# A change to a kernel

A Trainium2 kernel in raw Bass. Each change is traced through the code before it is run; then its result is given, and at the end why.

## The inputs

From the reference program:

~~~python
D_MODEL = 1024
BATCH = 1
SEQ = 256
DEPTH = 2
MEM_LEN = 256
A_HEADS = 4
A_HEAD_DIM = 64
A_WIDTH = A_HEADS * A_HEAD_DIM
CHUNK = 128
MLA_HEADS = 8
MLA_NOPE = 64
MLA_ROPE = 32
MLA_V = 64
Q_LORA = 256
KV_LORA = 128
MLA_WIDTH = MLA_HEADS * MLA_V
Q_BLOCK = 128
ROPE_BASE = 10000.0
C_WIDTH = 256
CONV_W = 3
D_WIDTH = 256
POOL_WINDOWS = (2, 4, 8, 16)
D_GROUP = D_WIDTH // len(POOL_WINDOWS)
MIX_WIDTH = A_WIDTH + MLA_WIDTH + C_WIDTH + D_WIDTH
P_A = 2 * A_WIDTH
P_B = Q_LORA + KV_LORA + MLA_ROPE
P_C = 3 * C_WIDTH
P_D = D_WIDTH
P_IN = P_A + P_B + P_C + P_D
X_HEADS = 4
X_HEAD_DIM = D_MODEL // X_HEADS
N_EXPERTS = 16
N_GROUPS = 4
EXPERTS_PER_GROUP = N_EXPERTS // N_GROUPS
TOP_K = 2
D_FF_EXPERT = 256
ALPHA = (2 * DEPTH) ** 0.25
BETA = (8 * DEPTH) ** -0.25
EPS = 1e-6
kernel_name = "hybrid_headgroup_deepnorm_moe_trunk"
~~~

The reference program's inputs, by name, type and shape:

~~~text
x: float32 [1, 256, 1024]
mem: float32 [1, 256, 1024]
positions: int32 [1, 256]
w_in: float32 [2, 1024, 1952]
gmlp_v_norm_g: float32 [2, 256]
gmlp_w_s: float32 [2, 4, 128, 128]
gmlp_b_s: float32 [2, 4, 128]
mla_q_norm_g: float32 [2, 256]
mla_w_uq: float32 [2, 256, 768]
mla_kv_norm_g: float32 [2, 128]
mla_w_ukv: float32 [2, 128, 1024]
conv_w: float32 [2, 3, 256]
pool_w: float32 [2, 4, 64, 64]
pool_scale: float32 [2, 256]
w_out: float32 [2, 1280, 1024]
ln1_g: float32 [2, 1024]
ln1_b: float32 [2, 1024]
xattn_wq: float32 [2, 1024, 1024]
xattn_wk: float32 [2, 1024, 1024]
xattn_wv: float32 [2, 1024, 1024]
xattn_wo: float32 [2, 1024, 1024]
ln2_g: float32 [2, 1024]
ln2_b: float32 [2, 1024]
router_w: float32 [1024, 16]
router_b: float32 [16]
moe_w_gate: float32 [2, 16, 1024, 256]
moe_w_up: float32 [2, 16, 1024, 256]
moe_w_down: float32 [2, 16, 256, 1024]
ln3_g: float32 [2, 1024]
ln3_b: float32 [2, 1024]
~~~

## The kernel

This version passes the check below. Parts that the changes do not touch are left out, as marked.

~~~python
from contextlib import ExitStack
import numpy as np
import concourse.bass as bass
from concourse import mybir
F32 = mybir.dt.float32
F32R = mybir.dt.float32r
BF16 = mybir.dt.bfloat16
I32 = mybir.dt.int32
ALU = mybir.AluOpType
ACT = mybir.ActivationFunctionType
AX_X = mybir.AxisListType.X
P = 128
# ... lines 13 to 21 left out
EPS = 1e-6
# ... lines 23 to 32 left out
RAW_SLOTS = 6
# ... lines 34 to 44 left out
U_Q = U_V + 4
U_O = U_Q + 4
U_MOE = U_O + 4
# ... lines 48 to 73 left out
def hybrid_trunk_kernel(nc, x, mem, positions, w_in, gmlp_v_norm_g, gmlp_w_s, gmlp_b_s, mla_q_norm_g,
# ... lines 75 to 77 left out
    _, SEQ, D = x.shape
    DEPTH = w_in.shape[0]
    E = router_w.shape[1]
    T = SEQ // P
    DC = D // P
# ... lines 83 to 93 left out
    SLOT = [u % RAW_SLOTS for u in range(U_MOE)] + [m % RING for m in range(3 * E)]
    SPLIT_AT = [u % SPLIT_SLOTS for u in range(U_O + 2)] + [SPLIT_SLOTS, U_O % SPLIT_SLOTS]
    USERS = [[u for u in range(UNITS) if SLOT[u] == k] for k in range(RING)]
    JOBS = ring_jobs()
# ... lines 98 to 100 left out
    ACT_LAYER = sum(by == "act" for _, by in JOBS)
    DVE_LAYER = sum(by == "dve" for _, by in JOBS)
    MISC_LAYER = sum(n not in unit_jobs for n, _ in JOBS)
    PRO = 1
    def emptied(name, l):
        i = INDEX[name]
        by = JOBS[i][1]
        n = sum(b == by for _, b in JOBS[:i + 1])
        return (l * ACT_LAYER + n) if by == "act" else (l * DVE_LAYER + n + PRO)
    def misc_done(name, l):
        return l * MISC_LAYER + sum(n not in unit_jobs for n, _ in JOBS[:INDEX[name] + 1]) + PRO
    def used(u, l):
# ... lines 113 to 124 stand in the diff
    with ExitStack() as ctx:
        def sb(name, shape, dt=F32):
            return ctx.enter_context(nc.sbuf_tensor(name, shape, dt))
        def sem(name):
            return ctx.enter_context(nc.semaphore(name))
# ... lines 130 to 134 left out
        X = sb("X", [P, T, D])
# ... lines 136 to 139 left out
        xT = x_slots[:, 0, :, :]
        mem_kT = sb("mem_kT", [P, T * D])
# ... lines 142 to 144 left out
        ln_w = sb("ln_w", [P, 2, D])
# ... lines 146 to 174 left out
        lv = sb("lv", [P, T])
        lr = sb("lr", [P, T])
        minus_mean = sb("minus_mean", [P, 1])
        neg_mean = sb("neg_mean", [P, T])
        shift = sb("shift", [P, T])
        ln2_cols = sb("ln2_cols", [P, 2, DEPTH, DC])
        about_mean = sb("about_mean", [P, 1])
        gates = sb("gates", [P, T, E])
        half_gates = sb("half_gates", [P, T, PAIRS, 4], F32R)
        before = sb("before", [P, P])
# ... lines 185 to 191 left out
        arena = sb("arena", [P, 12656])
        def rounded(name, off, *shape):
            return nc.alloc_sbuf_tensor_at(name, [P, *shape], F32R, offset=ARENA + 4 * off)
        def at(off, *shape):
            n = int(np.prod(shape))
            v = arena[:, off:off + n]
            if len(shape) == 2:
                v = v.rearrange("p (a b) -> p a b", a=shape[0])
            return v
# ... lines 201 to 220 left out
        wuq_in = at(10096, 2, MLA_HEADS * (NOPE + ROPE))
        lent = at(10096, 2048)
# ... lines 223 to 227 left out
        passed = at(0, D)
# ... lines 229 to 234 left out
        xv = at(2048, T, D)
        qT = at(4096, DC, SEQ)
        xprobs = at(6144, 4, 512)
        xprobsT = at(8192, 2, 512)
        gbc = at(0, E, SEQ)
        m_th = at(4096, 512)
# ... lines 241 to 246 stand in the diff
        xn_lo = rounded("xn_lo", 0, T, DC, P)
        z = at(6144, T, D)
        ln2_w = [nc.alloc_sbuf_tensor_at(f"ln2_w{i}", [P, D], F32, offset=Y_HI + 4 * YC * SEQ * i)[:] for i in range(2)]
        s_t = at(4096, 2, FF)
        s_th = wsT[:].rearrange("p a b -> p (a b)").rearrange("p (a b) -> p a b", a=2)
        h_t = at(4608, 2, FF)
        to_token = rounded("to_token", 6000, PAIRS, SEQ)
        x_third = at(8048, DC, SEQ)
        ang = at(2048, 4, SEQ)
        pos_i = at(3072, SEQ)
        ring = ctx.enter_context(nc.psum_tensor("ring", [P, 4, 512], F32))
        quad = ctx.enter_context(nc.psum_tensor("quad", [P, 4, 512], F32))
        def bank(name):
            return ring[:, INDEX[name] % 4, :]
# ... lines 261 to 281 left out
        def bank2(name):
            return bank(name).rearrange("p (a b) -> p a b", a=2)
# ... lines 284 to 286 left out
        unit_used = sem("unit_used")
# ... lines 288 to 300 left out
        const_full = sem("const_full")
        small_full = sem("small_full")
# ... lines 303 to 308 stand in the diff
        dense_x = sem("dense_x")
        dense_turned = sem("dense_turned")
# ... lines 311 to 313 left out
        ln_sum = sem("ln_sum")
        ln_stats = sem("ln_stats")
# ... lines 316 to 337 left out
        xn_hi_done = sem("xn_hi_done")
        xn_lo_done = sem("xn_lo_done")
# ... lines 340 to 357 left out
        moe_tanh = sem("moe_tanh")
        h_ready = sem("h_ready")
# ... lines 360 to 365 stand in the diff
        def up_unit(e):
            return U_MOE + MOE.index(("u", e))
        def down_unit(e):
            return U_MOE + MOE.index(("d", e))
# ... lines 370 to 382 left out
        KV_PIECES = ((slice(0, 160), slice(0, 160)), (slice(160, 176), slice(144, 160)), (slice(176, 192), slice(128, 144)))
# ... lines 384 to 387 left out
        def _(sp):
            def load(u, l, src, shape):
                before_me = [v for v in USERS[SLOT[u]] if v < u]
                if SLOT[u] > LENT and not before_me:
                    sp.wait_ge(unit_used, used(U_O + 2, l))
                elif SLOT[u] == LENT and not before_me:
                    sp.wait_ge(misc_ready, misc_done("cs3", l))
                elif SLOT[u] >= RAW_SLOTS and not before_me:
                    last = max(v for v in range(U_MOE) if SPLIT_AT[v] == (SLOT[u] - RAW_SLOTS) // 2)
                    sp.wait_ge(unit_used, used(last, l))
                elif before_me and before_me[-1] < U_MOE:
                    sp.wait_ge(split_done, split(before_me[-1], l))
                elif before_me:
                    sp.wait_ge(unit_used, used(before_me[-1], l))
                elif l:
                    sp.wait_ge(unit_used, used(USERS[SLOT[u]][-1], l - 1))
                sp.sem_inc(sp_passed, 1)
                n = int(np.prod(shape))
                dst = slot_view(u)[:, 0:n].rearrange("p (a b) -> p a b", a=shape[0])
                sp.dma_start(dst, src).then_inc(raw_full[SLOT[u]], 16)
# ... lines 408 to 415 left out
            def load_positions():
                with nc.allow_non_contiguous_dma(reason="small vectors, one element a partition"):
                    sp.dma_start(pos_i.bitcast(I32), positions[0].partition_broadcast(P)).then_inc(pre_full, 16)
                    sp.dma_start(freq[:, 0:1], rope_freq.rearrange("(p a) -> p a", a=1)).then_inc(pre_full, 16)
                    sp.dma_start(freq[:, 1:2], rope_sign.rearrange("(p a) -> p a", a=1)).then_inc(pre_full, 16)
            for l in range(DEPTH):
# ... lines 422 to 427 left out
                if l == 0:
                    sp.dma_start(rw[:], router_w.rearrange("(p c) e -> p c e", c=DC)).then_inc(rw_full, 16)
                for i in range(K_EARLY):
                    load(K_UNITS[i], l, by_columns(xattn_wk[l], 256 * i, 256), (DC, 256))
                for i, (c0, n) in enumerate(OUT_CHUNKS):
                    src = w_out[l, c0 * P:(c0 + n) * P, :].rearrange("(c p) n -> p c n", p=P)
                    load(U_OUT + i, l, src, (n, D))
                for i in range(K_EARLY, 4):
                    load(K_UNITS[i], l, by_columns(xattn_wk[l], 256 * i, 256), (DC, 256))
                for i in range(4):
                    load(U_V + i, l, xattn_wv[l].rearrange("(p c) n -> p c n", c=DC)[:, 2 * i:2 * i + 2, :], (2, D))
                for i in range(4):
                    load(U_Q + i, l, by_columns(xattn_wq[l], 256 * i, 256), (DC, 256))
                for i in range(4):
                    src = xattn_wo[l, 2 * i * P:(2 * i + 2) * P, :].rearrange("(c p) n -> p c n", p=P)
                    load(U_O + i, l, src, (2, D))
                for m, (what, e) in enumerate(MOE):
# ... lines 445 to 452 stand in the diff
            nc.gpsimd.memset(ident[:], 0.0)
            nc.gpsimd.memset(causal[:], 0.0)
# ... lines 455 to 468 left out
            def load_small(l):
                if l:
                    pool.wait_ge(misc_ready, misc_done("cs3", l - 1))
                with nc.allow_non_contiguous_dma(reason="small vectors, one element a partition"):
# ... lines 473 to 486 left out
            def load_lent(l):
                if l:
                    for k in (LENT + 1, LENT):
                        pool.wait_ge(unit_used, used(USERS[k][-1], l - 1))
                pool.dma_start(wuq_in, mla_w_uq[l].rearrange("(c p) n -> p c n", p=P)).then_inc(small_full, 16)
                pool.dma_start(mem_in, mem[0].rearrange("(t p) d -> p t d", p=P)).then_inc(mem_full, 16)
            pool.wait_ge(raw_full[2], 16)
# ... lines 494 to 502 stand in the diff
                def load_ln(g, b, n):
                    if n:
                        pool.wait_ge(ln_read, 2 * T * n)
                    pool.dma_start(ln_w[:, 0, :], g.partition_broadcast(P)).then_inc(ln_full, 16)
# ... lines 507 to 517 stand in the diff
                        if i == 1:
                            pool.drain()
                            nc.gpsimd.tensor_tensor(shift[:, t:t + 1], neg_mean[:, t:t + 1], lr[:, t:t + 1],
                                                    ALU.mult).then_inc(shift_ready, 1)
# ... lines 522 to 524 left out
                pool.wait_ge(vms_ready, l + 1)
                nc.gpsimd.tensor_tensor(vrs[:], vms[:], minus_half[:, 0:2], ALU.pow).then_inc(vrs_ready, 1)
                pool.wait_ge(small_full, SMALL_LAYER * (l + 1))
# ... lines 528 to 533 stand in the diff
                pool.wait_ge(unit_used, used(U_O + 3, l))
                pool.dma_start(ln2_w[0], ln2_g[l].partition_broadcast(P)).then_inc(ln2_full, 16)
                pool.dma_start(ln2_w[1], ln2_b[l].partition_broadcast(P)).then_inc(ln2_full, 16)
                if l + 1 < DEPTH:
                    load_small(l + 1)
                ln_power(2)
                if l + 1 < DEPTH:
                    load_lent(l + 1)
        @block.scalar
        def _(act):
            def slot_free(u, l):
                if SPLIT_AT[u] == SPLIT_SLOTS:
                    act.wait_ge(unit_used, used(U_Q + 3, l))
                elif u >= SPLIT_SLOTS:
                    act.wait_ge(unit_used, used(max(v for v in range(u) if SPLIT_AT[v] == SPLIT_AT[u]), l))
                elif l:
                    act.wait_ge(unit_used, used(max(USERS[RAW_SLOTS + 2 * u + i][-1] for i in range(2)), l - 1))
            def hi_half(u, l, n, a):
# ... lines 552 to 555 left out
                nc.scalar.copy(unit_slot(u, 0, n)[:, s], raw[:, SLOT[u], s]).then_inc(hi_done, 1)
# ... lines 557 to 567 left out
            def move(name, l, dst, src, scale=1.0, unit=None):
                if unit is None:
                    act.wait_ge(misc_ready, misc_done(name, l))
                else:
                    act.wait_ge(unit_used, used(unit, l))
                nc.scalar.activation(dst, src, ACT.Copy, scale=scale).then_inc(act_emptied, 1)
            def x_high(name, l, x_hi=x_hi):
                for j in range(4):
                    act.wait_ge(misc_ready, misc_done(f"{name}{j}", l))
                    t, c = j // 2, 4 * (j % 2)
                    nc.scalar.copy(x_hi[:, c:c + 4, t * P:(t + 1) * P],
                                   bank(f"{name}{j}").rearrange("p (a b) -> p a b", a=4)).then_inc(xhi_done, 1)
            def exps(h, l):
# ... lines 581 to 583 left out
                p = bank(f"s{h}")
                nc.scalar.activation(probs[:, h % 4, 0:128], p[:, 0:128], ACT.Exp, bias=smax[:, h, 0:1],
                                     accum_out=ssum[:, h, 0:1])
                nc.scalar.activation(probs[:, h % 4, 128:384], p[:, 128:384], ACT.Exp, bias=smax[:, h, 1:2],
                                     accum_out=ssum[:, h, 1:2])
                act.drain().then_inc(act_emptied, 1)
            def probs_t(h, l):
                if h >= 2:
                    act.wait_ge(misc_ready, misc_done(f"pv{h // 2 - 1}", l))
                move(f"pt{h}", l, probsT[:, h % 2, :], bank(f"pt{h}")[:, 0:384])
            def gelu_t(n, l):
                act.wait_ge(gelu_arg, l * 2 + (n + 1))
                nc.scalar.activation(th, gt, ACT.Tanh, scale=GELU_SCALE).then_inc(gelu_tanh, 1)
# ... lines 597 to 606 stand in the diff
            for l in range(DEPTH):
                def ahead(u):
                    hi(u + SPLIT_SLOTS, l, size.get(u + SPLIT_SLOTS, NORMAL))
# ... lines 610 to 633 left out
                for i in range(2):
                    act.wait_ge(misc_ready, misc_done(f"kn{i}", l))
                    nc.scalar.activation(keys_of(4 * i, slice(0, 64), 2), bank2(f"kn{i}")[0:64], ACT.Copy)
                    nc.scalar.activation(keys_of(4 * i + 2, slice(0, 64), 2), bank2(f"kn{i}")[64:P],
                                         ACT.Copy).then_inc(act_emptied, 1)
# ... lines 639 to 685 left out
                for t in range(T):
                    for a in range(2):
                        last = nc.scalar.copy(xv[:, t, 512 * a:512 * a + 512], quad[:, 2 * t + a, :])
                last.then_inc(values_moved, 1)
                def queries(i):
                    move(f"xq{i}", l, qT[:, 2 * i:2 * i + 2, :], bank2(f"xq{i}"), scale=256.0 ** -0.5, unit=U_Q + i)
                def x_exps(h):
                    act.wait_ge(xmax_ready, l * X_HEADS + (h + 1))
                    for t in range(T):
                        nc.scalar.activation(xprobs[:, h, 256 * t:256 * t + 256],
                                             bank(f"cs{h}")[:, 256 * t:256 * t + 256], ACT.Exp,
                                             bias=smax[:, h, t:t + 1], accum_out=ssum[:, h, t:t + 1])
# ... lines 698 to 719 left out
                ahead(U_O)
                ahead(U_O + 1)
                def turned_x(j):
                    t, c = j // 2, 4 * (j % 2)
                    move(f"xc{j}", l, xT[:, c:c + 4, t * P:(t + 1) * P], bank(f"xc{j}").rearrange("p (a b) -> p a b", a=4))
# ... lines 725 to 746 stand in the diff
                act.wait_ge(fits_ready, l + 1)
                act.sem_inc(act_passed, 1)
                with act.If(act.value_load(fits[0:1, 0:1], min_val=0, max_val=1)):
                    act.sem_inc(act_emptied, 8)
                    def early_move():
                        for c in range(4):
                            act.wait_ge(gathered, l * 16 + (c + 1))
                            nc.scalar.activation(x_slots[:, :, c, :], gather_bank(0, c).rearrange("p (a b) -> p a b", a=2),
                                                 ACT.Identity, bias=ln2_cols[:, 1, l, c:c + 1],
                                                 scale=ln2_cols[:, 0, l, c:c + 1]).then_inc(gath_act, 1)
                    def late_move(r):
                        for c in (0, 2):
                            act.wait_ge(gathered, l * 16 + (8 + 4 * r + c + 1))
                            k = 4 * r + c
                            nc.scalar.activation(late_rows(r)[:, c, :], gather_bank(1, c), ACT.Identity,
                                                 bias=ln2_cols[:, 1, l, k:k + 1],
                                                 scale=ln2_cols[:, 0, l, k:k + 1]).then_inc(gath_act, 1)
                    def slots_tanh(j):
                        tanh(s_th[:, j % 2, :], ring[:, gate_bank(j), 0:FF], 2 * j + 1, 2)
                    def turned_move(j):
                        act.wait_ge(turned, l * PAIRS + (j + 1))
                        nc.scalar.copy(h_t[:, j % 2, :], ring[:, 0, 0:FF]).then_inc(turned_moved, 1)
                    def out_high(j):
                        act.wait_ge(half_out, l * PAIRS + (j + 1))
                        for a in range(2):
                            if a:
                                act.wait_ge(unit_used, used(down_unit(2 * j + 1), l))
                            nc.scalar.copy(y_of(y_hi, j, a),
# ... lines 775 to 780 left out
                    for b in range(4):
                        last = nc.scalar.copy(to_token[:, 2 * b:2 * b + 2, :],
                                              quad[:, b, :].rearrange("p (a b) -> p a b", a=2))
                    last.then_inc(to_token_moved, 1)
# ... lines 785 to 790 left out
                        turned_move(j)
                        out_high(j - 1)
# ... lines 793 to 799 stand in the diff
                        if e:
                            act.wait_ge(gate_read, l * E + e)
                        tanh(m_th, ring[:, 2 * (e % 2), :], e, 1)
                    act.sem_inc(gath_act, 8)
                    act.sem_inc(to_token_moved, 1)
                    act.sem_inc(turned_moved, PAIRS)
                    act.sem_inc(out_hi, 2 * PAIRS)
                    layer_end()
        @block.vector
        def _(dve):
            def lo_half(u, l, n, a):
                dve.wait_ge(hi_done, l * (2 * U_MOE) + (2 * u + a + 1))
                s = slice(a * n // 2, (a + 1) * n // 2)
# ... lines 813 to 870 left out
            def norm_add(t, a):
                s = slice(512 * a, 512 * a + 512)
                nc.vector.scalar_tensor_tensor(X[:, t, s], X[:, t, s], ALPHA, quad[:, 2 * t + a, :], ALU.mult, ALU.add)
            def norm_part(t, a):
                nc.vector.bn_stats(bn[:, t, a, :], X[:, t, 512 * a:512 * a + 512])
            def norm_var(t, negated=False):
# ... lines 877 to 881 left out
                nc.vector.tensor_scalar(lv[:, t:t + 1], mv[:, t, 1:2], EPS, None, ALU.add).then_inc(ln_var, 1)
# ... lines 883 to 886 left out
            def norm_stats(t):
                for a in range(2):
                    norm_part(t, a)
# ... lines 890 to 901 stand in the diff
                norm_added(0)
                dve.wait_ge(done, count)
                norm_added(1)
                dve.sem_inc(ln_sum, 1)
                splits[0]()
                norm_stats(0)
                splits[1]()
                dve.wait_ge(ln_full, l * 64 + 32)
# ... lines 910 to 916 stand in the diff
                for a in range(2):
                    norm_part(0, a)
                norm_var(0, negated=True)
                dve.wait_ge(half_ready, l + 1)
# ... lines 921 to 932 stand in the diff
                    nc.vector.scalar_tensor_tensor(X[:, t, :], X[:, t, :], mv[:, t, 0:1], ln2_w[0], ALU.subtract, ALU.mult)
                dve.drain()
                for t in range(T):
                    nc.vector.scalar_tensor_tensor(X[:, t, :], X[:, t, :], lr[:, t:t + 1], ln2_w[1], ALU.mult, ALU.add)
                dve.drain().then_inc(dense_x, 1)
# ... lines 938 to 944 stand in the diff
                dve.wait_ge(ln_full, l * 64 + 64)
                norm_affine(2, l, 0)
                norm_affine(2, l, 1)
            dve.sem_inc(x_ready, T)
            dve.sem_inc(dve_emptied, PRO)
            NORMAL = 2048
            size = {1: DC * 160}
            for l in range(DEPTH):
                def split_pair(i):
                    dve.wait_ge(misc_ready, misc_done(f"pv{i}", l))
                    src = bank(f"pv{i}")[:, 0:SEQ]
# ... lines 956 to 960 left out
                def ahead(u):
                    lo(u + SPLIT_SLOTS, l, size.get(u + SPLIT_SLOTS, NORMAL))
# ... lines 963 to 995 left out
                dve.wait_ge(unit_used, used(1, l))
# ... lines 997 to 1018 left out
                nc.vector.tensor_scalar(ms[:, 0:2], bank("ssq")[:, 0:2], 1.0 / QL, EPS, ALU.mult,
                                        ALU.add).then_inc(dve_emptied, 1)
                dve.wait_ge(misc_ready, misc_done("ssk", l))
                nc.vector.tensor_scalar(ms[:, 2:4], bank("ssk")[:, 0:2], 1.0 / P, EPS, ALU.mult,
                                        ALU.add).then_inc(dve_emptied, 1)
# ... lines 1024 to 1028 left out
                for t in range(T):
                    nc.vector.tensor_tensor_reduce(out=gt[:, t, :], in0=vz[:, t, :], in1=vz[:, t, :],
                                                   scale=0.25 / 256, scalar=EPS, op0=ALU.mult, op1=ALU.add,
                                                   accum_out=vms[:, t:t + 1])
# ... lines 1033 to 1055 left out
                for t in range(T):
# ... lines 1057 to 1067 left out
                    nc.vector.tensor_tensor(r, r, b, ALU.add)
                    dve.drain().then_inc(rope_ready, 1)
                nc.vector.memset(pa[:, :, 0:PAD], 0.0)
# ... lines 1071 to 1077 stand in the diff
                dve.drain()
                nc.vector.tensor_tensor(pc[:, :, 2:], pb_[:, :, 2:], pb_[:, :, 0:W - 2], ALU.add)
                dve.drain()
                nc.vector.tensor_tensor(pb_[:, 1, 4:], pc[:, 1, 4:], pc[:, 1, 0:W - 4], ALU.add)
                dve.drain()
                nc.vector.tensor_tensor(pc[64:, 1, 8:], pb_[64:, 1, 8:], pb_[64:, 1, 0:W - 8], ALU.add)
                dve.drain()
                halves = ((slice(0, 64), 0, pb_), (slice(64, P), 0, pc), (slice(0, 64), 1, pb_), (slice(64, P), 1, pc))
# ... lines 1086 to 1181 left out
                for i in range(2):
                    ahead(U_O + i)
                def view(v, dims):
# ... lines 1185 to 1208 stand in the diff
                dve.drain()
                for t in range(T):
                    if t:
                        dve.wait_ge(misc_ready, misc_done("rt1", l))
                    nc.vector.scalar_tensor_tensor(score[:, t, :], bank(f"rt{t}")[:, 0:E], lr[:, t:t + 1], rt[:, 0, t, :],
                                                   ALU.mult, ALU.add).then_inc(dve_emptied, 1)
                dve.wait_ge(scores_ready, l + 1)
                nc.vector.tensor_scalar(score, score, 1.0, None, ALU.add)
# ... lines 1217 to 1220 left out
                nc.vector.tensor_tensor(sel, score, rbb, ALU.add)
# ... lines 1222 to 1276 left out
                    dve.drain().then_inc(gates_ready, 1)
                one_hot(0, 0)
# ... lines 1279 to 1286 stand in the diff
                        x_low("xa", l + 1, 0, lambda: lo_half(0, l + 1, NORMAL, 0))
                        lo_half(0, l + 1, NORMAL, 1)
                        lo_rotary(l + 1)
                with dve.If(dve.value_load(fits[0:1, 0:1], min_val=0, max_val=1)):
                    def early_move():
                        for c in range(4, 8):
                            dve.wait_ge(gathered, l * 16 + (c + 1))
                            nc.vector.tensor_scalar(x_slots[:, :, c, :], gather_bank(0, c).rearrange("p (a b) -> p a b", a=2),
                                                    ln2_cols[:, 0, l, c:c + 1], ln2_cols[:, 1, l, c:c + 1], ALU.mult,
                                                    ALU.add).then_inc(gath_dve, 1)
                    def late_move(r):
                        for c in (1, 3):
                            dve.wait_ge(gathered, l * 16 + (8 + 4 * r + c + 1))
                            k = 4 * r + c
                            nc.vector.tensor_scalar(late_rows(r)[:, c, :], gather_bank(1, c), ln2_cols[:, 0, l, k:k + 1],
                                                    ln2_cols[:, 1, l, k:k + 1], ALU.mult, ALU.add).then_inc(gath_dve, 1)
                    def hidden(j):
# ... lines 1304 to 1308 left out
                        dve.wait_ge(unit_used, used(up_unit(2 * j + 1), l))
                        nc.vector.scalar_tensor_tensor(t, t, slot_gates[:, j:j + 1], ring[:, 1, 0:FF], ALU.mult,
                                                       ALU.mult).then_inc(h_ready, 2)
                    def out_low(j):
                        for a in range(2):
                            dve.wait_ge(out_hi, l * 2 * PAIRS + (2 * j + a + 1))
                            last = nc.vector.tensor_tensor(y_of(y_lo, j, a),
                                                           out_bank(j, a).rearrange("p (a b) -> p a b", a=2),
                                                           y_of(y_hi, j, a).bitcast(F32), ALU.subtract)
                            last.then_inc(out_split, 1)
# ... lines 1319 to 1323 left out
                    dve.sem_inc(dense_xT, 1)
# ... lines 1325 to 1344 left out
                with dve.Else():
                    def hidden(e):
# ... lines 1347 to 1349 left out
                        nc.vector.scalar_tensor_tensor(t, m_th, 1.0, g, ALU.add, ALU.mult).then_inc(gate_read, 1)
                        dve.drain()
                        dve.wait_ge(unit_used, used(up_unit(e), l))
# ... lines 1353 to 1359 left out
                        if e >= 4:
                            dve.wait_ge(unit_used, used(down_unit(e - 4), l))
# ... lines 1362 to 1367 left out
                    dve.sem_inc(slots_ready, 2)
# ... lines 1369 to 1378 left out
                    dve.sem_inc(gath_dve, 8)
                    dve.sem_inc(out_split, 2 * PAIRS)
                    layer_end()
        @block.tensor
        def _(pe):
            mm = nc.tensor.matmul
            def free(name, l):
                i = INDEX[name]
                if i >= 4:
                    last, by = JOBS[i - 4]
                    pe.wait_ge(act_emptied if by == "act" else dve_emptied, emptied(last, l))
# ... lines 1390 to 1404 left out
            def project(name, u, l, *x_parts):
# ... lines 1406 to 1409 left out
                r.then_inc(unit_used, 1)
            def into_quad(a_hi, a_lo, c0, n, u, l, first, last, values=False):
# ... lines 1412 to 1422 left out
                r.then_inc(unit_used, 1)
            def keep_busy(name, l, n):
                o = free(name, l)
                for _ in range(n):
                    mm(o[:, 0:P], ident[:], ident[:], start=True, stop=True)
# ... lines 1428 to 1446 left out
            pe.sem_inc(misc_ready, PRO)
# ... lines 1448 to 1469 left out
            def first_unit(l):
# ... lines 1471 to 1486 left out
                r.then_inc(unit_used, 1)
            for l in range(DEPTH):
# ... lines 1489 to 1494 left out
                rows_out(o[:, SEQ:], 1, lambda v: v[:, KV_COLS - P:], l, n=KV_COLS).then_inc(unit_used, 1)
# ... lines 1496 to 1503 left out
                r.then_inc(unit_used, 1)
# ... lines 1505 to 1596 left out
                pe.sem_inc(pe_passed, 1)
# ... lines 1598 to 1663 left out
                def x_out(i, k, t, a):
                    s = slice(t * P, (t + 1) * P)
                    c = slice(512 * a, 512 * a + 512)
                    h, lw = unit_views(U_O + i, 2, D)
                    return three(quad[:, 2 * t + a, :], y_hi[:, 2 * i + k, s], y_lo[:, 2 * i + k, s], h[:, k, c], lw[:, k, c],
                                 False, i == 3 and k == 1)
                for i in range(1, 4):
                    pe.wait_ge(y_ready, l * 11 + (8 + i))
                    pe.wait_ge(split_done, split(U_O + i, l))
# ... lines 1673 to 1680 left out
                for i in range(1, 4):
                    for k in range(2):
                        r = x_out(i, k, 1, 1)
                    r.then_inc(unit_used, 1)
                every = ones[:, 0:1].to_broadcast([P, P])
# ... lines 1686 to 1694 stand in the diff
                pe.wait_ge(act_emptied, emptied("xc1", l))
# ... lines 1696 to 1702 stand in the diff
                mm(counts[:, 0:T * E], before[:], member, start=True, stop=True)
                mm(counts[:, T * E:], every, member, start=True, stop=True).then_inc(placed, 1)
                keep_busy("gb1", l, 6)
                def part(half, c, t, x_part, first=False, last=False):
                    one_hot = to_slot(t)[:, 512 * half:512 * half + 512]
# ... lines 1708 to 1714 stand in the diff
                            pe.wait_ge(quad_free, l * (3 * T) + 2 * T)
                        else:
                            pe.wait_ge(slots_ready, l * 4 + 1)
                        for c in chunks:
# ... lines 1719 to 1729 stand in the diff
                    for c in range(4 * r, 4 * r + 4):
                        for t in range(T):
                            part(1, c, t, xn_hi, first=True)
                            last = part(1, c, t, xn_lo, last=True)
                        last.then_inc(gathered, 1)
# ... lines 1735 to 1737 left out
                pe.sem_inc(pe_passed, 1)
                with pe.If(pe.value_load(fits[0:1, 0:1], min_val=0, max_val=1)):
                    pe.sem_inc(misc_ready, 8)
                    pe.sem_inc(dense_turned, 1)
# ... lines 1742 to 1744 left out
                    def gates_of_slots():
                        for j in range(PAIRS):
                            for t in range(T):
                                r = mm(ring[:, 3, 4 * j:4 * j + 4], to_slot(t)[:, j * P:(j + 1) * P],
# ... lines 1749 to 1761 left out
                    def project_slots(j, b, unit):
# ... lines 1763 to 1769 left out
                        r.then_inc(unit_used, 2)
# ... lines 1771 to 1785 left out
                    def down(j):
# ... lines 1787 to 1798 left out
                        r.then_inc(unit_used, 2)
# ... lines 1800 to 1835 left out
                with pe.Else():
# ... lines 1837 to 1845 left out
                    def moe_in(b, u):
# ... lines 1847 to 1852 left out
                        r.then_inc(unit_used, 1)
                    def moe_down(e):
# ... lines 1855 to 1868 left out
                        r.then_inc(unit_used, 1)
# ... lines 1870 to 1890 left out
                    pe.sem_inc(gathered, 8)
                    pe.sem_inc(slot_gated, 1)
                    pe.sem_inc(to_token_done, 1)
                    pe.sem_inc(turned, PAIRS)
                    pe.sem_inc(half_out, PAIRS)
# ... lines 1896 to 1928 left out
~~~

## The check

Each version is built for the chip and then run in the instruction-level simulator with its race detector on. The run must end, and the outputs must be finite and agree with the reference within bounds. A version can fail by a data race, a semaphore race, a deadlock, NaN or inf, wrong values, a read of memory that it has not written, or a refusal by the build. The simulator fills memory that was never written with NaN and refuses most reads of bytes that still belong to an earlier tile.

## Change 1, to the kernel above

~~~diff
--- before.py
+++ after.py
@@ -113,12 +113,13 @@
         return l * UNITS + (u + 1)
     def split(u, l):
         return l * U_MOE + (u + 1)
-    BY_VECTOR = (1, 2)
-    def norms_of(l, i, chosen):
-        return l * len(chosen) + sum(j < i for j in chosen)
+    SCALAR_TILE = {0: 1, 2: 0}
+    BY_SCALAR = sorted(SCALAR_TILE)
+    BY_VECTOR = [(i, t) for i in range(3) for t in range(T) if SCALAR_TILE.get(i) != t]
+    def stats_made(l, i):
+        return l * len(BY_SCALAR) + BY_SCALAR.index(i) + 1
     def var_made(l, i, t):
-        return 3 * l + i + norms_of(l, i, BY_VECTOR) + (t + 1)
-    BY_SCALAR = [i for i in range(3) if i not in BY_VECTOR]
+        return l * len(BY_VECTOR) + BY_VECTOR.index((i, t)) + 1
     def landed(u, l):
         users = USERS[SLOT[u]]
         return 16 * (l * len(users) + users.index(u) + 1)
@@ -241,6 +242,7 @@
         m_t = at(4608, 2, 512)
         rt = at(5632, 7, T * E).rearrange("p a (t e) -> p a t e", t=T)
         rw_parts = at(4352, 2, DC * E).rearrange("p a (c e) -> p a c e", c=DC)
+        rw_row = at(4352, 2 * DC * E)
         precede = at(4352, 8, PER_GROUP * PER_GROUP)
         precede2 = at(4480, 8, PER_GROUP * PER_GROUP)
         xn_hi = rounded("xn_hi", 2048, T, DC, P)
@@ -303,6 +305,7 @@
         ln_full = sem("ln_full")
         ln_read = sem("ln_read")
         ln2_full = sem("ln2_full")
+        cols_full = sem("cols_full")
         shift_ready = sem("shift_ready")
         router_ready = sem("router_ready")
         scores_ready = sem("scores_ready")
@@ -360,6 +363,7 @@
         rope_arg = sem("rope_arg")
         rope_sined = sem("rope_sined")
         stored = sem("stored")
+        half_normed = sem("half_normed")
         block = ctx.enter_context(nc.Block())
         def gate_unit(e):
             return U_MOE + MOE.index(("g", e))
@@ -445,8 +449,9 @@
                     expert(l, e, what, U_MOE + m)
             for t in range(T):
                 sp.wait_ge(x_ready, T + 3 * T * DEPTH - T + t + 1)
-                sp.dma_start(out[0, t * P:(t + 1) * P, :], X[:, t, :]).then_inc(stored, 16)
-            sp.wait_ge(stored, 16 * T)
+                s = slice(D // 2 * t, D)
+                sp.dma_start(out[0, t * P:(t + 1) * P, s], X[:, t, s]).then_inc(stored, 16)
+            sp.wait_ge(stored, 16 * (T + 1))
         SMALL_LAYER = 16 * 17
         @block.gpsimd
         def _(pool):
@@ -494,9 +499,6 @@
             pool.dma_start(pinv[:], pool_inv).then_inc(const_full, 16)
             pool.dma_start(order[:], pair_order).then_inc(const_full, 16)
             pool.dma_start(rb[:], router_b.partition_broadcast(P)).then_inc(const_full, 16)
-            with nc.allow_non_contiguous_dma(reason="a norm's gain and bias by column"):
-                pool.dma_start(ln2_cols[:, 0], ln2_g.rearrange("l (p c) -> p l c", c=DC)).then_inc(const_full, 16)
-                pool.dma_start(ln2_cols[:, 1], ln2_b.rearrange("l (p c) -> p l c", c=DC)).then_inc(const_full, 16)
             load_small(0)
             load_lent(0)
             for l in range(DEPTH):
@@ -507,11 +509,11 @@
                     pool.dma_start(ln_w[:, 1, :], b.partition_broadcast(P)).then_inc(ln_full, 16)
                 def ln_power(i):
                     for t in range(T):
-                        if t == 0 or i in BY_VECTOR:
+                        if SCALAR_TILE.get(i) != t:
                             pool.wait_ge(ln_var, var_made(l, i, t))
                         else:
-                            pool.wait_ge(ln_stats, norms_of(l, i, BY_SCALAR) + 1)
-                            nc.gpsimd.tensor_scalar(lv[:, 1:2], about_mean[:], 1.0 / D, EPS, ALU.mult, ALU.add)
+                            pool.wait_ge(ln_stats, stats_made(l, i))
+                            nc.gpsimd.tensor_scalar(lv[:, t:t + 1], about_mean[:], 1.0 / D, EPS, ALU.mult, ALU.add)
                             pool.drain()
                         nc.gpsimd.tensor_tensor(lr[:, t:t + 1], lv[:, t:t + 1], minus_half[:, 0:1],
                                                 ALU.pow).then_inc(ln_rstd, 1)
@@ -528,6 +530,10 @@
                 nc.gpsimd.affine_select(out=ws[:], in_=ws[:], compare_op=ALU.is_ge, fill=0.0, base=0,
                                         pattern=[[0, A_HEADS], [-1, CHUNK]],
                                         channel_multiplier=1).then_inc(ws_masked, 1)
+                if l == 0:
+                    with nc.allow_non_contiguous_dma(reason="a norm's gain and bias by column"):
+                        pool.dma_start(ln2_cols[:, 0], ln2_g.rearrange("l (p c) -> p l c", c=DC)).then_inc(cols_full, 16)
+                        pool.dma_start(ln2_cols[:, 1], ln2_b.rearrange("l (p c) -> p l c", c=DC)).then_inc(cols_full, 16)
                 ln_power(0)
                 load_ln(ln3_g[l], ln3_b[l], 2 * l + 1)
                 ln_power(1)
@@ -597,10 +603,11 @@
             for t in range(T):
                 act.dma_start(X[:, t, :], x[0, t * P:(t + 1) * P, :]).then_inc(start_full[t], 16)
             def norm_stats(n, l):
-                act.wait_ge(ln_sum, norms_of(l, n, BY_SCALAR) + 1)
-                nc.scalar.activation(passed, X[:, 1, :], ACT.Copy, scale=-1.0 / D, accum_out=minus_mean[:])
+                t = SCALAR_TILE[n]
+                act.wait_ge(ln_sum, stats_made(l, n))
+                nc.scalar.activation(passed, X[:, t, :], ACT.Copy, scale=-1.0 / D, accum_out=minus_mean[:])
                 act.drain()
-                nc.scalar.activation(passed, X[:, 1, :], ACT.Square, bias=minus_mean[:], accum_out=about_mean[:])
+                nc.scalar.activation(passed, X[:, t, :], ACT.Square, bias=minus_mean[:], accum_out=about_mean[:])
                 act.drain().then_inc(ln_stats, 1)
             NORMAL = 2048
             size = {1: DC * 160}
@@ -725,22 +732,30 @@
                 def normal(t):
                     act.wait_ge(shift_ready, l * T + t + 1)
                     nc.scalar.activation(z[:, t, :], X[:, t, :], ACT.Identity, bias=shift[:, t:t + 1], scale=lr[:, t:t + 1])
-                def rows_high(t):
-                    act.drain()
-                    nc.scalar.copy(xn_hi[:, t], z[:, t, :].rearrange("p (q c) -> p c q", c=DC)).then_inc(xn_hi_done, 1)
+                def rows_high(t, chunks):
+                    nc.scalar.copy(xn_hi[:, t, chunks, :],
+                                   z[:, t, :].rearrange("p (q c) -> p c q", c=DC)[:, chunks, :]).then_inc(xn_hi_done, 1)
                 normal(0)
-                rows_high(0)
+                act.drain()
+                rows_high(0, slice(0, DC // 2))
+                rows_high(0, slice(DC // 2, DC))
                 for j in range(4):
                     turned_x(j)
                 normal(1)
                 act.wait_ge(dve_emptied, emptied("rt1", l))
                 nc.scalar.activation(rt[:, 1], rt[:, 1], ACT.Exp, scale=-1.0).then_inc(scores_ready, 1)
-                rows_high(1)
+                act.drain()
+                rows_high(1, slice(0, DC))
                 def layer_end():
                     if l + 1 < DEPTH:
                         hi(0, l + 1, NORMAL)
+                    norm_stats(2, l)
+                    if l + 1 < DEPTH:
                         hi_rotary(l + 1)
                         x_high("xa", l + 1)
+                    else:
+                        act.wait_ge(half_normed, 1)
+                        act.dma_start(out[0, P:2 * P, 0:D // 2], X[:, 1, 0:D // 2]).then_inc(stored, 16)
                 def tanh(dst, src, e, n):
                     act.wait_ge(unit_used, used(gate_unit(e), l))
                     nc.scalar.activation(dst, src, ACT.Tanh, scale=0.5).then_inc(moe_tanh, n)
@@ -793,7 +808,7 @@
                     out_high(PAIRS - 1)
                     layer_end()
                 with act.Else():
-                    act.wait_ge(xn_lo_done, 3 * (l + 1))
+                    act.wait_ge(xn_lo_done, 4 * (l + 1))
                     for i in range(8):
                         move(f"gb{i}", l, gbc[:, 2 * i:2 * i + 2, :], bank2(f"gb{i}"), scale=0.5)
                     for e in range(E):
@@ -890,12 +905,19 @@
                 norm_var(t)
             def norm_affine(n, l, t):
                 dve.wait_ge(ln_rstd, l * (3 * T) + (n * T + t + 1))
-                by_scalar = t == 1 and n in BY_SCALAR
+                by_scalar = SCALAR_TILE.get(n) == t
                 mean, op = (minus_mean[:], ALU.add) if by_scalar else (mv[:, t, 0:1], ALU.subtract)
                 nc.vector.scalar_tensor_tensor(X[:, t, :], X[:, t, :], mean, ln_w[:, 0, :], op, ALU.mult).then_inc(ln_read, 1)
                 dve.drain()
-                nc.vector.scalar_tensor_tensor(X[:, t, :], X[:, t, :], lr[:, t:t + 1], ln_w[:, 1, :],
-                                               ALU.mult, ALU.add).then_inc(ln_read, 1)
+                if n == 2 and l + 1 == DEPTH and t == 1:
+                    for s in (slice(0, D // 2), slice(D // 2, D)):
+                        last = nc.vector.scalar_tensor_tensor(X[:, t, s], X[:, t, s], lr[:, t:t + 1], ln_w[:, 1, s],
+                                                              ALU.mult, ALU.add)
+                        if s.start == 0:
+                            last.then_inc(half_normed, 1)
+                else:
+                    nc.vector.scalar_tensor_tensor(X[:, t, :], X[:, t, :], lr[:, t:t + 1], ln_w[:, 1, :],
+                                                   ALU.mult, ALU.add).then_inc(ln_read, 1)
                 dve.drain().then_inc(x_ready, 1)
             def first_norm(l, done, count, splits):
                 dve.wait_ge(quad_ready, l * 3 + 1)
@@ -910,7 +932,7 @@
                 norm_affine(0, l, 0)
                 splits[2]()
                 norm_affine(0, l, 1)
-            def second_sums(l, done, count):
+            def second_sums(l, done, count, rows_low):
                 dve.wait_ge(quad_ready, l * 3 + 2)
                 norm_added(0)
                 dve.sem_inc(x_ready, 1)
@@ -921,12 +943,14 @@
                 norm_add(1, 0)
                 dve.drain()
                 norm_part(1, 0)
+                rows_low(0, slice(0, DC // 2), 1)
                 dve.wait_ge(done, count)
                 norm_add(1, 1)
                 dve.drain().then_inc(x_ready, 1)
                 dve.sem_inc(quad_free, 1)
                 norm_part(1, 1)
                 norm_var(1, negated=True)
+                dve.wait_ge(shift_ready, l * T + T)
             def second_affine(l):
                 dve.wait_ge(ln2_full, 32 * (l + 1))
                 for t in range(T):
@@ -938,7 +962,7 @@
             def third_norm(l, done, count):
                 dve.wait_ge(quad_ready, l * 3 + 3)
                 norm_added(0)
-                norm_stats(0)
+                dve.sem_inc(ln_sum, 1)
                 dve.wait_ge(done, count)
                 norm_added(1)
                 norm_stats(1)
@@ -1071,7 +1095,7 @@
                 nc.vector.memset(pb_[:, :, 0:1], 0.0)
                 nc.vector.memset(pc[:, :, 0:2], 0.0)
                 dve.drain()
-                dve.wait_ge(const_full, 80)
+                dve.wait_ge(const_full, 48)
                 dve.wait_ge(act_emptied, emptied("d", l))
                 W = PAD + SEQ
                 nc.vector.tensor_tensor(pb_[:, :, 1:], pa[:, :, 1:], pa[:, :, 0:W - 1], ALU.add)
@@ -1185,24 +1209,24 @@
                     return bass.AP(v.tensor, v.offset, [list(v.ap[0])] + dims)
                 if l == 0:
                     dve.wait_ge(rw_full, 16)
+                    dve.wait_ge(cols_full, 32)
                 for a in range(2):
                     nc.vector.tensor_tensor(rw_parts[:, a], rw[:], view(ln2_cols[:, a, l, :], [[1, DC], [0, E]]), ALU.mult)
                 dve.drain()
                 for a in range(2):
                     nc.vector.tensor_reduce(rt[:, 3, a, :], rw_parts[:, a].rearrange("p c e -> p e c"), AX_X, ALU.add)
                 dve.drain().then_inc(router_ready, 1)
-                second_sums(l, unit_used, used(U_O + 3, l))
-                def rows_low(t, chunks):
-                    dve.wait_ge(xn_hi_done, l * T + t + 1)
+                def rows_low(t, chunks, made):
+                    dve.wait_ge(xn_hi_done, l * 3 + made)
                     nc.vector.tensor_tensor(xn_lo[:, t, chunks, :],
                                             z[:, t, :].rearrange("p (q c) -> p c q", c=DC)[:, chunks, :],
                                             xn_hi[:, t, chunks, :].bitcast(F32), ALU.subtract).then_inc(xn_lo_done, 1)
-                rows_low(0, slice(0, DC))
+                second_sums(l, unit_used, used(U_O + 3, l), rows_low)
+                rows_low(0, slice(DC // 2, DC), 2)
                 score, sel, rank, weight, grp, member = (rt[:, i] for i in range(1, 7))
                 dve.wait_ge(misc_ready, misc_done("rt0", l))
-                nc.vector.tensor_copy(sel, bank("rt0")[:, E:3 * E].rearrange("p (a e) -> p a e", a=2))
-                dve.drain()
-                dve.wait_ge(shift_ready, l * T + T)
+                nc.vector.tensor_copy(sel, bank("rt0")[:, P:P + 2 * E].rearrange("p (a e) -> p a e", a=2))
+                dve.drain()
                 for t in range(T):
                     nc.vector.scalar_tensor_tensor(rt[:, 0, t, :], sel[:, 0, :], shift[:, t:t + 1], sel[:, 1, :],
                                                    ALU.mult, ALU.add)
@@ -1279,8 +1303,8 @@
                 one_hot(0, 1)
                 nc.vector.tensor_scalar(fits[:], grp[:, 0, 12:13], float(TILE_SLOTS), None, ALU.is_le)
                 dve.drain().then_inc(fits_ready, 1)
-                rows_low(1, slice(0, DC // 2))
-                rows_low(1, slice(DC // 2, DC))
+                rows_low(1, slice(0, DC // 2), 3)
+                rows_low(1, slice(DC // 2, DC), 3)
                 def layer_end():
                     third_norm(l, moe_done, l + 1)
                     if l + 1 < DEPTH:
@@ -1686,9 +1710,9 @@
                 def logits(t):
                     o = free(f"rt{t}", l)
                     if t == 0:
-                        mm(o[:, E:3 * E], every, rt[:, 3].rearrange("p a e -> p (a e)"), start=True, stop=True)
+                        mm(o[:, P:P + 2 * E], every, rt[:, 3].rearrange("p a e -> p (a e)"), start=True, stop=True)
                     for k in range(DC):
-                        r = mm(o[:, 0:E], xT[:, k, t * P:(t + 1) * P], rw_parts[:, 0, k, :], start=k == 0, stop=k == DC - 1)
+                        r = mm(o[:, 0:P], xT[:, k, t * P:(t + 1) * P], rw_row[:, E * k:E * k + P], start=k == 0, stop=k == DC - 1)
                     r.then_inc(misc_ready, 1)
                 transpose_x("xc", l, 2)
                 pe.wait_ge(router_ready, l + 1)
@@ -1696,7 +1720,7 @@
                 logits(0)
                 pe.wait_ge(act_emptied, emptied("xc3", l))
                 logits(1)
-                keep_busy("gb1", l, 29)
+                keep_busy("gb1", l, 27)
                 pe.wait_ge(member_ready, l + 1)
                 counts = bank("rt0")[:, 256:256 + 2 * T * E]
                 member = rt[:, 6].rearrange("p t e -> p (t e)")
@@ -1708,7 +1732,7 @@
                     return mm(tile_slots(gather_bank(half, c), t), x_part[:, t, c, :], tile_slots(one_hot, t), start=first,
                               stop=last)
                 def gather_early():
-                    pe.wait_ge(xn_lo_done, l * 3 + 1)
+                    pe.wait_ge(xn_lo_done, l * 4 + 2)
                     for h in range(2):
                         chunks = range(4 * h, 4 * h + 4)
                         if h:
@@ -1719,11 +1743,11 @@
                             part(0, c, 0, xn_hi, first=True)
                             part(0, c, 0, xn_lo, last=True)
                         if not h:
-                            pe.wait_ge(xn_hi_done, l * T + T)
+                            pe.wait_ge(xn_hi_done, l * 3 + 3)
                             pe.wait_ge(slots_ready, l * 4 + 2)
                         for c in chunks:
                             part(0, c, 1, xn_hi, first=True)
-                        pe.wait_ge(xn_lo_done, l * 3 + 2 + h)
+                        pe.wait_ge(xn_lo_done, l * 4 + 3 + h)
                         for c in chunks:
                             part(0, c, 1, xn_lo, last=True).then_inc(gathered, 1)
                 def gather_late(r):
~~~

### Trace

1. Hunks, in order.
 - `SCALAR_TILE = {0: 1, 2: 0}`: new counts for `ln_var`, `ln_stats`, `ln_sum`.
 - `rw_row`: 256-wide alias of arena 4352..4608.
 - New semaphores `cols_full`, `half_normed`.
 - SP stores tile 1 columns 512..1024 only; the final wait is 48.
 - Pool: `ln2_cols` DMAs move to after `ws_masked`; `ln_power` picks the tile.
 - ACT `norm_stats` takes tile `t`; `rows_high` takes chunks; `layer_end` gains statistics and a store.
 - Dense ACT wait becomes `4 * (l + 1)`.
 - DVE: `norm_affine` splits its last pass; `second_sums` gains `rows_low` and the `shift_ready` wait; `third_norm` drops `norm_stats(0)`; the `const_full` wait becomes 48.
 - PE: logits 128 wide, `every` sums at columns 128..160, 27 busy matmuls, new `xn_hi_done` and `xn_lo_done` counts.

2. Norm counts. `BY_VECTOR` is [(0,0),(1,0),(1,1),(2,1)] and `BY_SCALAR` is [0,2].
 DVE raises `ln_var` in `norm_stats(0)` of the first norm, twice in `second_sums`, and in `norm_stats(1)` of the third. That is four per layer, in list order: layer 0 gives 1,2,3,4 and layer 1 gives 5..8.
 `ln_sum` and `ln_stats` rise twice a layer. Layer 0 waits for 1 and 2, layer 1 for 3 and 4. The counts agree.

3. Could the third norm's tile 0 race over its small columns? DVE issues `norm_added(0)` then `dve.sem_inc(ln_sum, 1)`, the same pair that `first_norm` uses for tile 1. The body of `norm_added` is left out.
 ACT reads X[:,0], drains, and raises `ln_stats`. Pool then writes `lv[:, 0:1]`, drains, and writes `lr[:, 0:1]`. `norm_affine(2, l, 0)` waits for `ln_rstd` 6l+5 before it reads `minus_mean` and overwrites X[:,0].
 Earlier readers of `lr[:,0]` are ACT's `normal(0)`, before ACT's own drain, and DVE's scores, before `ln_sum`. The old `minus_mean` and `about_mean` readers precede the `ln_rstd` that DVE consumed in norm 0. Every pair is ordered.

4. ACT now writes `passed`, arena 0..1024, at layer end. Who still reads there?
 `xn_lo` is 0..2048 and `gbc` 0..4096. PE's gathers of `xn_lo` raise `gathered`, which ACT and DVE wait on before their moves. DVE's dense `hidden` uses come before `third_norm` in program order, hence before `ln_sum`.
 Load destinations of `load_small` are left out. `load_lent(l + 1)` follows `ln_power(2)`, which waits for `ln_stats`. No printed line leaves a reader behind.

5. Does ACT's order at layer end deadlock? `hi(0, l + 1, NORMAL)` precedes `norm_stats(2, l)`. Its printed slot wait is for MoE units of layer l on PE, and the raw load waits for old units as well. PE's remaining work needs no third norm. `x_high("xa", l + 1)`, which needs the finished X, stays after the statistics. No cycle appears.

6. Final stores. At l=1, t=1, the first half pass raises `half_normed` to 1, and ACT then stores columns 0..512 while DVE writes 512..1024. The Trainium skill's PSUM page says an increment attached to an engine instruction fires on its completion, so the first half has landed.
 `x_ready`: 2 at start plus 6 a layer gives 13 and 14 for the two SP waits. SP adds 32 and ACT 16 to `stored`; 48 is the full sum, so partial counts of three DMAs cannot satisfy the wait. The destinations are disjoint.
 `ln_read` loses one in the last norm only, and no later `load_ln` exists. Both runtime branches call `layer_end`, one of them executing.

7. `const_full`: after removal, the printed increments are pinv, order and rb, 3×16=48; the old 80 was that plus 32. `cols_full` reaches 32 with two DMAs and DVE waits for exactly 32 before its first read. ACT reads `ln2_cols` after `gathered`, which follows PE's routing work, which follows DVE's `router_ready`. Coverage moved with the loads.

8. Logits. `rw_row[:, E*k:E*k+P]` runs from 0..128 at k=0, through 48..176 at k=3, to 112..240 at k=7, within 256. Both `rw_parts` halves are written and drained before `router_ready`, so the extra columns are finite. Output columns 0..16 still use `rw_parts[:, 0, k, :]`.
 PSUM ranges 0..128, 128..160 and 256..320 do not overlap in rt0. The `start` at k=0 clears bits, not the finished sums, by the PSUM page, and those sums take no later addition.
 `precede2`, 4480..4608, is now under PE's reads. DVE can rank only after the score loop waits for `rt1`, whose increment sits on the last of those matmuls. The alias closes on that wait.

9. Row splits. `rows_high` raises `xn_hi_done` three times a layer: 3l+1 and 3l+2 for tile 0's halves, 3l+3 for tile 1. `rows_low` waits for 1, 2, 3, 3 and raises `xn_lo_done` four times. PE waits for 4l+2, then 4l+3 and 4l+4; dense ACT for 4l+4.
 ACT's `drain` now stands before each first `rows_high` of a tile, after `normal`; the Exp between touches `rt`, not z.

10. Does `rows_low(0, slice(0, DC // 2), 1)` inside `second_sums` hang? It needs `normal(0)`, `shift_ready` 2l+1, and `ln_var` 4l+2, raised by `norm_var(0)` earlier in the same function. Pool's preceding `load_ln` needs `ln_read` 4(2l+1), complete after the first norm. PE's last output products need no DVE step after `half_ready`. The end wait, 2l+2, follows `norm_var(1)`. It ends.

11. That call writes arena 0..512 before the `used(U_O + 3, l)` wait. Is PE still reading those bytes in `x_out`? It reads `y_hi`, `y_lo` and `unit_views`. `Y_HI` is a base of its own beside `ARENA`; printed cross-attention buffers are xv 2048..4096, qT 4096..6144, xprobs 6144..8192 and xprobsT 8192..9216.
 U_O+2 uses an extra split slot, free after `U_Q + 3`; its address is left out. No printed line puts it in 0..512, so this remains the open risk.

12. Forecast: the counts, waits and ranges close. The riskiest new access is the early `xn_lo` write; its input is closed by `dve.wait_ge(xn_hi_done, l * 3 + made)`, and its destination overlaps no printed live buffer. A pass is expected, with a data race as the residual possibility.

Verdict before the run: it passes the check (chance of passing: 80 in 100).

### Result

The version passed the check. It also gave the right result on a Trainium2 chip.

## Why change 1 passed

A near version failed with a data race:

~~~text
RaceCondition: Single-core race (core 0)
READ(arena) without proper synchronization with prior op WRITE(arena) which is Activation instruction #161, but this READ is only synchronized with Activation instructions through #160.
Prior Instruction I-987 : ACT Activation wait:S[shift_ready]>=2 out=[dt.float32@arena_set+7168:[[12656, 128], [1, 1024]]] in=[dt.float32@X_set+1024:[[2048, 128], [1, 1024]], dt.float32@shift_set+1:[[2, 128], [1, 1]], dt.float32@lr_set+1:[[2, 128], [1, 1]], 0] func=ActivationFunctionType.Identity 
[cut]
~~~

From that version to this one:

~~~diff
--- before.py
+++ after.py
@@ -745,4 +745,5 @@
                 act.wait_ge(dve_emptied, emptied("rt1", l))
                 nc.scalar.activation(rt[:, 1], rt[:, 1], ACT.Exp, scale=-1.0).then_inc(scores_ready, 1)
+                act.drain()
                 rows_high(1, slice(0, DC))
                 def layer_end():
~~~

The weakest place is z: `normal(t)` writes it and `rows_high` reads it back on the same ACT queue. The old `rows_high` opened with its own `act.drain()`. The change takes that out, because tile 0's rows are now copied in two calls, so each first call needs a drain at its call site. For tile 1 that is the `act.drain()` after the Exp and before `rows_high(1, slice(0, DC))`.

The near version lacks exactly that line. Its message names the prior write as an Activation with `arena_set+7168`, which is z at 6144 plus 1024, so `normal(1)`; the wait `S[shift_ready]>=2` agrees. The unordered reader is cut off, but is likely the copy in `rows_high(1)`. The Exp standing between the two did not count as an ordering.

The rule comes from the message and the one-line repair: queue order behind an ACT write does not by itself order a later ACT read of it. The Trainium skill's VectorE page measures same-engine stale reads, with one ScalarE case of an accumulator output used as the next `scale`. It also says one intervening DVE op removed the effect, but states nothing like that for ACT. Whether this ACT pair misreads on a chip was not run.

The trace in hindsight. The forecast was right. Step 9 decided it: it found the drain before each first `rows_high` of a tile and noted that the Exp touches `rt`, not z.

Step 3 is false where it says the "old `minus_mean` and `about_mean` readers precede the `ln_rstd` that DVE consumed in norm 0". The `minus_mean` reader is `norm_affine(0, l, 1)`, which runs after waiting for `ln_rstd` 6l+2; DVE's order and its drain put it before the third norm's `ln_sum`. Its list of earlier `lr[:,0]` readers is also short: DVE's `second_affine` reads `lr[:, t:t+1]` too, and drains after it. The conclusion stands.

Steps 3, 4, 8, 10 and 11 rested partly on left-out lines: the body of `norm_added`, the small loads, the rank writes, the output products, and the address behind U_O+2. The pass settles step 11's open risk for this build.

To carry over. When a drain inside a helper is moved out to its callers, check every call that reads what the same engine has just written; an unrelated instruction on the ACT queue in between did not satisfy the checker.
